# A change to a kernel

A Trainium2 kernel in raw Bass. Each change is traced through the code before it is run; then its result is given, and at the end why.

## The inputs

From the reference program:

~~~python
D_MODEL = 1024
BATCH = 1
SEQ = 256
DEPTH = 1
GRID_W = 64
CTX_LEN = 256
HEAD_DIM = 64
ATTN_HEADS = 8
ATTN_KV_HEADS = 2
GQA_GROUP = ATTN_HEADS // ATTN_KV_HEADS
RET_HEADS = 8
ATTN_WIDTH = ATTN_HEADS * HEAD_DIM
KV_WIDTH = ATTN_KV_HEADS * HEAD_DIM
RET_WIDTH = RET_HEADS * HEAD_DIM
MIX_WIDTH = ATTN_WIDTH + RET_WIDTH
IN_PROJ_WIDTH = ATTN_WIDTH + 2 * KV_WIDTH + 4 * RET_WIDTH
SPLITS = (ATTN_WIDTH, ATTN_WIDTH + KV_WIDTH, ATTN_WIDTH + 2 * KV_WIDTH,
          ATTN_WIDTH + 2 * KV_WIDTH + RET_WIDTH, ATTN_WIDTH + 2 * KV_WIDTH + 2 * RET_WIDTH,
          ATTN_WIDTH + 2 * KV_WIDTH + 3 * RET_WIDTH)
FFN_HIDDEN = -(-8 * D_MODEL // (3 * 256)) * 256
N_MOD = 6
QBLOCK = 128
RET_CHUNK = 128
ROPE_BASE = 10000.0
ATTN_SCALE = HEAD_DIM ** -0.5
EPS = 1e-6
D_MIX = D_MODEL
HGRN_W = D_MIX // 2
CONV_W = D_MIX - HGRN_W
HGRN_HEADS = 4
HGRN_DV = HGRN_W // HGRN_HEADS
HGRN_DK = 128
HGRN_F = HGRN_HEADS * HGRN_DK
CONV_GROUPS = 8
CONV_K = 3
CHUNK = 64
def setup_inputs(seed=0):
    out = dict(first_inputs(seed))
    for name, value in second_inputs(seed + 1).items():
        if name != "x":
            out[name + "_2"] = value
    return out
def setup_inputs(seed=0):
    import zlib
    import numpy as np
    out = dict(_drawn_inputs(seed))
    spreads = {}
    factors = {'g_post_mix': 2.733,
     'g_post_ffn': 2.841,
     'q_norm_g': 8.0,
     'k_norm_g': 8.0,
     'ffn1_norm_2': 5.902,
     'mix_norm_2': 2.919,
     'lb_param_2': 8.0,
     'hgrn_out_norm_2': 8.0,
     'xattn_norm_2': 8.0,
     'mem_norm_2': 8.0,
     'ffn2_norm_2': 24.046,
     'final_norm_2': 8.085}
    for name, (base, spread) in spreads.items():
        noise = np.random.default_rng([zlib.crc32(name.encode()), seed]).standard_normal(out[name].shape)
        drawn = base * np.exp(spread * noise) if base else spread * noise
        out[name] = __import__('jax').numpy.asarray(drawn.astype(out[name].dtype))
    for name, factor in factors.items():
        out[name] = (out[name] * factor).astype(out[name].dtype)
    return out
~~~

## The kernel

This version passes the check below. Parts that the changes do not touch are left out, as marked.

~~~python
from contextlib import ExitStack
import numpy as np
import concourse.bass as bass
from concourse import mybir
F32 = mybir.dt.float32
F32R = mybir.dt.float32r
I32 = mybir.dt.int32
ALU = mybir.AluOpType
ACT = mybir.ActivationFunctionType
AX = mybir.AxisListType
P = 128
T = 256
TB = T // P
D = 1024
KC = D // P
HD = 64
HEADS = 8
# ... lines 18 to 20 left out
FFN = 2816
UP = FFN // 256
HG_HEADS = 4
MEM_HEADS = 4
MEM_HD = D // MEM_HEADS
EPS = 1e-6
UNIT = 2048
# ... lines 28 to 45 stand in the diff
N_MOD = 24
# ... lines 47 to 54 stand in the diff
    for _ in range(MODS_BEHIND.get(_v, 0)):
# ... lines 56 to 61 left out
def mods_behind(v):
    u = RAW_AT[("w", v)] + 1
    mods = []
    while STREAM[u][0] == "mod":
# ... lines 66 to 78 stand in the diff
_at = 0
# ... lines 80 to 92 left out
def shape_constants():
    i = np.arange(P, dtype=np.float32)
    ident = np.eye(P, dtype=np.float32)
# ... lines 96 to 101 left out
    rows = lambda a: np.broadcast_to(a, (P, a.shape[-1]))
    ctx_dist = np.stack([T - 1 - i, T - 1 - (i + P), i, i + P], axis=1)
    inv = (10000.0 ** (-np.arange(HD // 4, dtype=np.float32) / (HD // 4))).astype(np.float32)
    row, col = np.floor(t / 64), t % 64
# ... lines 106 to 127 left out
    def streamed(self, name, bank):
        self.of[name] = (bank, self.fills[bank], None)
        self.fills[bank] += 1
    def signalled(self, name, bank):
        self.of[name] = (bank, self.fills[bank], self.signals[bank])
        self.fills[bank] += 1
        self.signals[bank] += 1
FIRST_T = [(stage, 2 * half + e) for half in range(2) for stage in ("xT", "ctxT") for e in range(2)]
def plan_banks():
    plan = BankPlan()
# ... lines 138 to 146 left out
        for tb in range(TB):
# ... lines 148 to 153 left out
        for tb in range(TB):
# ... lines 155 to 170 left out
    for tb in range(TB):
# ... lines 172 to 175 left out
    for tb in range(TB):
        plan.streamed(("qr", tb), 1 + tb)
    plan.signalled(("kaT", 0), 0)
    for tb in range(TB):
        plan.streamed(("gr", tb), 5 + tb)
    for q in range(2):
        plan.signalled(("qaT", q), 3 + q)
    for q in range(2):
# ... lines 184 to 193 stand in the diff
    plan.streamed(("ret", 1), 2)
    for r in range(HEADS):
        plan.signalled(("ret_scores", r), 1 + 2 * (r % 2))
    for c in range(2):
        for tb in range(TB):
# ... lines 199 to 206 left out
    values(1, [5, 7])
# ... lines 208 to 213 stand in the diff
            plan.streamed((part, tb), bank)
# ... lines 215 to 226 left out
    for blk in range(TB):
        plan.signalled(("decay", LEVELS, blk), [4, 7][blk])
# ... lines 229 to 234 stand in the diff
        for tb in range(TB):
            plan.streamed(("mix2_out", tb, c), tb * 2 + c)
    four_transposes("xattT")
    for c in range(2):
# ... lines 239 to 244 stand in the diff
        plan.signalled(("mprobsT", h), 5 + h % 2)
    for half in range(2):
        for tb in range(TB):
# ... lines 248 to 250 left out
        for tb in range(TB):
# ... lines 252 to 255 left out
def two_blocks_kernel(nc, io):
    plan = plan_banks()
# ... lines 258 to 260 left out
    def sem(name):
        if name not in named:
            named[name] = sems.enter_context(nc.semaphore(name))
        return named[name]
    with sems, stack:
        def sb(name, shape, dt=F32):
            return stack.enter_context(nc.sbuf_tensor(name, shape, dt))
        raw = sb("raw", [P, RING, UNIT])
        w_hi = sb("w_hi", [P, RING, UNIT], F32R)
        w_lo = sb("w_lo", [P, RING, UNIT], F32R)
# ... lines 271 to 276 left out
        memT_hi = over.enter_context(nc.sbuf_tensor("memT_hi", [P, KC, T], F32R))
        over.close()
        rows = sb("rows", [P, TB, D])
        memT_lo = sb("memT_lo", [P, KC, T], F32R)
        memKT = sb("memKT", [P, KC, T])
        memV = sb("memV", [P, TB, D])
# ... lines 283 to 292 left out
        mod_row = sb("mod_row", [P, 512])
# ... lines 294 to 298 left out
        ident = fixed[:, 0:P]
        ones = fixed[:, P:2 * P]
        def col(name, a=0, b=None):
            lo, hi = COLS[name]
            return cols[:, lo + a:(lo + b if b is not None else hi)]
# ... lines 304 to 338 left out
        krn = carve(at, TB, 512); y_mix = carve(at, TB, D); at += 1024
        qrn = carve(at, TB, 512); at += 1024
# ... lines 341 to 346 stand in the diff
        silu_gr = carve(at, TB, 512); tables = carve(at, 4, TB * HD); at += 1024
# ... lines 348 to 357 left out
        row_inv = sb("row_inv", [P, 16])
# ... lines 359 to 371 left out
        silu_zg = carve(at, TB, 512); at += 1024
# ... lines 373 to 379 stand in the diff
        qk_dec = [xn[:, b, :] for b in range(2)]
        mq = carve(0, TB, D)
        mqT = carve(2048, KC, T)
        mprobs = carve(4096, 2, T)
        mprobsT = carve(4608, 2, 4 * P)
        bank = [stack.enter_context(nc.psum_tensor(f"bank{b}", [P, 512], F32)) for b in range(8)]
        bank_full = [sem(f"bank{b}_full") for b in range(8)]
        bank_read = [sem(f"bank{b}_read") for b in range(8)]
        raw_ready = [sem(f"raw_ready{s}") for s in range(RING)]
        mod_used = sem("mod_used")
        hi_ready = sem("hi_ready")
        split_ready = sem("split_ready")
        split_used = sem("split_used")
        def free(eng, name):
            b, k, _ = plan.of[name]
            if k:
                eng.wait_ge(bank_read[b], k)
            return bank[b]
        def filled(eng, name):
            b, _, s = plan.of[name]
            eng.wait_ge(bank_full[b], s + 1)
            return bank[b]
        def read_out(eng, name):
            b, k, _ = plan.of[name]
            eng.wait_ge(bank_read[b], k + 1)
        def bank_of(name):
            return bank[plan.of[name][0]]
# ... lines 407 to 410 left out
        def raw_free(sp, u):
            kind, n = STREAM[u - RING]
            if kind == "w":
                sp.wait_ge(split_ready, n + 1)
# ... lines 415 to 418 left out
        def over_heads(ap, n, d):
            return ap.unsqueeze(1).to_broadcast([P, n, d])
        def product_done(eng, name, c):
# ... lines 422 to 428 stand in the diff
        def x_added(name, tb):
            return lambda eng: [read_out(eng, (*name, tb, c)) for c in range(2)]
# ... lines 431 to 433 left out
        def _(sp):
# ... lines 435 to 437 left out
            sp.dma_start(cols[:], io["cols"]).then_inc(sem("cols_loaded"), 16)
            sp.dma_start(fixed[:], io["fixed"]).then_inc(sem("fixed_loaded"), 16)
            for u in range(HEAD_UNITS):
                if u >= RING:
                    raw_free(sp, u)
                sp.dma_start(raw[:, u % RING, :], io["weights"][u]).then_inc(raw_ready[u % RING], 16)
# ... lines 444 to 446 left out
            for u in range(HEAD_UNITS, HEAD_UNITS + RING):
                raw_free(sp, u)
                sp.dma_start(raw[:, u % RING, :], io["weights"][u]).then_inc(raw_ready[u % RING], 16)
            assert first % RING == 0
            with sp.Fori(0, first // RING - 1) as i:
                for j in range(RING):
                    u0 = HEAD_UNITS + RING + j
                    sp.wait_ge(split_ready, i * RING + (W_REG + j + 1))
                    sp.dma_start(raw[:, u0 % RING, :], io["weights"][bass.ds(i * RING + u0, 1)].rearrange("a p n -> (a p) n"))\
                        .then_inc(raw_ready[u0 % RING], 16)
            for tb in range(TB):
                sp.wait_ge(sem("out_ready"), tb + 1)
                sp.dma_start(io["out"][tb], xn[:, tb, :]).then_inc(sem("stored"), 16)
            sp.wait_ge(sem("stored"), 16 * TB)
        @block.scalar
        def _(act):
            def high_part(v_slot, u_slot, loads, used, waits=True):
# ... lines 464 to 468 left out
            def split_to(n):
                while split[0] < min(n, N_W):
                    v = split[0]
                    u = RAW_AT[("w", v)]
                    high_part(v % RING, u % RING, 16 * (u // RING + 1), v - RING + 1, v >= RING)
                    split[0] += 1
            def used(v):
                act.wait_ge(split_used, v + 1)
# ... lines 477 to 482 left out
            def norm_stats(src, ready):
                ready(act)
                n = norms[0]
                norms[0] += 1
                if n:
                    act.wait_ge(sem("norm_rstd"), n)
                act.activation(squares_out[0], src[:, 0, :], ACT.Square, accum_out=ssq[:, 0:1]).then_inc(sem("norm_ss_a"), 1)
                act.wait_ge(sem("norm_ss_a"), n + 1)
                act.wait_ge(sem("norm_ss_v"), n + 1)
                act.activation(rms[:, :], ssq[:, :], ACT.Sqrt, scale=1.0 / D, bias=eps[:, 0:1]).then_inc(sem("norm_rms"), 1)
                act.wait_ge(sem("norm_rstd"), n + 1)
            squares_out = [memV[:, 0, :]]
            def norm_scale(src, dst):
                act.activation(dst[:, 0, :], src[:, 0, :], ACT.Copy, scale=rstd[:, 0:1]).then_inc(sem("xn_a"), 1)
            def split_T(stage, gain=None, shifted=False, hi=hT_hi, n=4, qs=None, first=0):
                for q in qs or range(n):
# ... lines 499 to 507 left out
                    else:
                        act.activation(hi[:, 2 * q, :], b[:, 0:T], ACT.Copy, scale=gain[:, 2 * q:2 * q + 1])
                        act.activation(hi[:, 2 * q + 1, :], b[:, T:2 * T], ACT.Copy, scale=gain[:, 2 * q + 1:2 * q + 2])\
                            .then_inc(sem("T_hi"), 1)
# ... lines 512 to 517 stand in the diff
                    filled(act, ("modT", g - 1))
# ... lines 519 to 521 left out
            act.activation(silu_c[:, :, 0:2], col("cond").rearrange("p (k c) -> p k c", c=2), ACT.Silu).then_inc(sem("silu_c"), 1)
            act.activation(lg_rows[:, :], col("decay_rows"), ACT.Exp).then_inc(sem("lg_exp"), 1)
            act.activation(lg_pairs[:, :], col("decay_pairs"), ACT.Exp).then_inc(sem("lg_exp"), 1)
            norm_stats(x, lambda e: e.wait_ge(sem("x_loaded"), 16))
            norm_scale(x, xn)
            norm_stats(ctx_in, lambda e: e.wait_ge(sem("ctx_loaded"), 16))
# ... lines 528 to 536 left out
            for fb in range(2):
                for jb in range(TB):
                    a = act.activation(ctx_decay[:, 2 * fb + jb, :], lg_rows[:, 8 * fb:8 * fb + 8], ACT.Exp,
                                       scale=c1("ctx_dist", 2 * fb + jb, 2 * fb + jb + 1))
                    a.then_inc(sem("ctx_decay"), 1)
            norm_stats(mem_in, lambda e: e.wait_ge(sem("mem_loaded"), 16))
# ... lines 543 to 588 left out
            ins.then_inc(read_sem(("kaT", 0)), 1)
# ... lines 590 to 596 stand in the diff
            for tb in range(TB):
# ... lines 598 to 606 stand in the diff
                if r >= 2:
                    read_out(act, ("ret_scores", r - 2))
                act.activation(decay_mats[r % 2], decay_arg, ACT.Exp).then_inc(sem("decay_mat"), 1)
            def query_decays(r):
                if r:
                    act.wait_ge(sem("q_decayed"), r)
# ... lines 613 to 639 stand in the diff
                    decays(0)
# ... lines 641 to 643 left out
            act.wait_ge(sem("att_step"), 2 * HEADS)
# ... lines 645 to 647 left out
            for r in range(2, HEADS):
# ... lines 649 to 660 stand in the diff
            for tb in range(TB):
                act.wait_ge(sem("ret_centred"), tb + 1)
                act.activation(probs[:, tb, :], xn[:, tb, 512:1024], ACT.Square).then_inc(sem("ret_sq"), 1)
# ... lines 664 to 691 left out
            def ffn(f):
                up, dn = W_UP[f], W_DN[f]
                def silu_gate(c, before):
                    act.wait_ge(split_used, before)
                    for tb in range(TB):
                        act.activation(gate[:, c % 3, tb, :], bank[(c % 3) * 2 + tb][:, 0:256], ACT.Silu,
                                       scale=rstd[:, tb:tb + 1] if f else 1.0)\
# ... lines 699 to 728 left out
            def pre_norm(stage, ready, gain, following):
                split_to(following + 2)
                split_T(stage, gain)
                norm_stats(x, ready)
                split_to(following + 3)
# ... lines 734 to 742 left out
            post_norm(("down", 0), 1)
# ... lines 744 to 758 stand in the diff
            act.wait_ge(sem("lb_diff"), 1)
# ... lines 760 to 816 left out
            act.wait_ge(sem("hgrn_ss"), TB)
# ... lines 818 to 829 stand in the diff
                for q in (2 * c, 2 * c + 1):
# ... lines 831 to 836 stand in the diff
                    act.wait_ge(sem("neg_max"), 16 + s + 1)
                    if h:
                        filled(act, ("mprobsT", h - 1))
# ... lines 840 to 851 stand in the diff
            norm_stats(x, x_added(("down", 2), 0))
        @block.vector
        def _(dve):
# ... lines 855 to 862 left out
            def low_part(v_slot, u_slot, count, n=slice(0, UNIT), last=True):
                dve.wait_ge(hi_ready, count)
                ins = dve.tensor_tensor(w_lo[:, v_slot, n], raw[:, u_slot, n], w_hi[:, v_slot, n].bitcast(F32), ALU.subtract)
                if last:
                    ins.then_inc(split_ready, 1)
            def low_to(n):
                while lows[0] < min(n, N_W):
                    v = lows[0]
                    low_part(v % RING, RAW_AT[("w", v)] % RING, v + 1)
                    lows[0] += 1
# ... lines 873 to 876 left out
            def norm_stats(src, ready):
                ready(dve)
                n = norms[0]
                norms[0] += 1
                dve.tensor_tensor_reduce(out=squares_out[0], in0=src[:, 1, :], in1=src[:, 1, :], scale=1.0, scalar=0.0,
                                         op0=ALU.mult, op1=ALU.add, accum_out=ssq[:, 1:2]).then_inc(sem("norm_ss_v"), 1)
                dve.wait_ge(sem("norm_rms"), n + 1)
                dve.reciprocal(rstd[:, :], rms[:, :]).then_inc(sem("norm_rstd"), 1)
                dve.wait_ge(sem("norm_rstd"), n + 1)
# ... lines 886 to 891 left out
                def whole(name, shift, hi, lo):
                    a, s = shift
                    b = filled(dve, name)
                    buf = shift_buf(shifts[0])
                    if shifts[0] >= 2:
                        read_out(dve, shifted_names[shifts[0] - 2])
                    for e in range(2):
                        k = 2 * name[1] + e
                        ins = dve.tensor_scalar(buf[:, e, :], b[:, e * T:(e + 1) * T], a[:, k:k + 1], s[:, k:k + 1],
                                                ALU.mult, ALU.add)
                    ins.then_inc(sem("full_T"), 1)
                    shifted_names.append(name)
                    shifts[0] += 1
# ... lines 905 to 1065 left out
            def negative_max(s, name, n, scale):
                b = filled(dve, name)
                chain(dve.reduce_max(row_max[:, s:s + 1], b[:, 0:n], AX.X))
                dve.tensor_scalar(row_max[:, s:s + 1], row_max[:, s:s + 1], -scale, None, ALU.mult).then_inc(sem("neg_max"), 1)
# ... lines 1070 to 1076 stand in the diff
                filled(dve, ("krT", 1))
                for tb in range(TB):
# ... lines 1079 to 1091 stand in the diff
                    mod_columns(2)
                if s in (2 * HEADS - 3, 2 * HEADS - 1):
                    decay_of((s - (2 * HEADS - 3)) // 2)
            for r in range(HEADS):
# ... lines 1096 to 1112 left out
                                                   op0=ALU.mult, op1=ALU.mult)
# ... lines 1114 to 1121 stand in the diff
                    chain(dve.tensor_tensor(gain_col[:, 1, :], mod[:, 40:48, 0], col("g_post_ffn"), ALU.mult))
                    dve.tensor_tensor(a_ffn[:, :], a_ffn[:, :], col("g_pre_ffn"), ALU.mult)
                if r in (3, 5):
                    g = (r - 3) // 2
                    dve.tensor_tensor(gain_diag[g].rearrange("p (k t) -> p k t", t=P), over_heads(ident, KC, P),
                                      heads_bc(gain_col[:, g, :], KC, P), ALU.mult).then_inc(sem("gain_diag"), 1)
                if r == 1:
                    for tb in range(TB):
                        hi_seen[0] += 1
                        dve.wait_ge(sem("T_hi"), hi_seen[0])
# ... lines 1132 to 1138 stand in the diff
                chain(dve.reduce_sum(row_max[:, tb * 8:tb * 8 + 8], heads(b[:, :]), AX.X))
# ... lines 1140 to 1184 left out
            def pre_norm(stage, ready, gain, following):
                split_T(stage, gain)
                low_to(following + 2)
                norm_stats(x, ready)
                low_to(following + 3)
# ... lines 1190 to 1242 left out
            pre_norm("ffn1T", x_added(("down", 0), 1), col("ffn1_norm"), W_UP[1])
# ... lines 1244 to 1250 stand in the diff
            dve.wait_ge(sem("lb_exp"), 1)
# ... lines 1252 to 1306 left out
            for level in range(LEVELS + 1):
# ... lines 1308 to 1317 left out
                if level == 4:
                    dve.wait_ge(split_used, W_IN2 + 10)
# ... lines 1320 to 1347 left out
            split_T("mix2oT", n=2)
# ... lines 1349 to 1360 stand in the diff
            inv = row_inv[:, 0:8].rearrange("p (h b) -> p h b", b=TB)
# ... lines 1362 to 1376 left out
            dve.wait_ge(sem("final_loaded"), 16)
# ... lines 1378 to 1381 left out
        def _(pe):
            def three(out, hi, lo, rhi, rlo, start, stop):
                pe.matmul(out, hi, rhi, start=start, stop=False)
                pe.matmul(out, hi, rlo, start=False, stop=False)
                return pe.matmul(out, lo, rhi, start=False, stop=stop)
            def unit(v, ready, tiles, ks, n, first, last, before={}):
                pe.wait_ge(split_ready, ready)
# ... lines 1389 to 1398 left out
            def project(v, names, tiles=None, halves=(0, 1), ready=None):
                tiles = tiles or [(hT_hi, hT_lo, 0), (hT_hi, hT_lo, 1)]
                for n, half in enumerate(halves):
                    if ready:
                        ready(half)
                    if n == 0:
                        outs = [free(pe, name) for name in names]
                    unit(v + n, v + n + 1, [(*t, o) for t, o in zip(tiles, outs)], range(4 * half, 4 * half + 4), 512,
                         n == 0, n == 1)
# ... lines 1408 to 1495 left out
            for part, units, tiles in [("kr", 2, both), ("vr", 2, both), ("kava", 1, both), ("qa", 2, both[:2]), ("qr", 2, both[:2]),
                                       ("gr", 2, both[:2])]:
                for e in range(units):
# ... lines 1499 to 1519 left out
                    if j < 10:
# ... lines 1521 to 1539 stand in the diff
                    pe.wait_ge(split_ready, v + 1)
                    outs = [(free(pe, ("memV", c, tb)) if half == 0 else bank_of(("memV", c, tb))) for tb in range(TB)]
                    for tb in range(TB):
                        t = slice(tb * P, (tb + 1) * P)
                        for e in range(4):
                            k = 4 * half + e
                            w = slice(e * 512, (e + 1) * 512)
                            ins = three(outs[tb][:, :], memT_hi[:, k, t], memT_lo[:, k, t], w_hi[:, v % RING, w],
                                        w_lo[:, v % RING, w], k == 0, k == KC - 1)
# ... lines 1549 to 1558 stand in the diff
                    read_out(pe, (name, q))
            for q in range(4):
                read_out(pe, ("memT", q))
            def scores(s):
                h, tb = s // 2, s % 2
                j, kv = h % GROUP, h // GROUP
                b = free(pe, ("scores", s))
                pe.matmul(b[:, :], qaT[:, j, tb * P:(tb + 1) * P], kaT[:, kv, :],
                          start=True, stop=True).then_inc(full_sem(("scores", s)), 1)
            def weighted(s):
                h, tb = s // 2, s % 2
                kv = h // GROUP
                read_out(pe, ("probsT", s))
                j = h % GROUP
                b = free(pe, ("att", tb))
                for kb, tile in enumerate((2, 3, 0, 1)):
                    ins = pe.matmul(b[:, j * P:(j + 1) * P], kava[:, tile, kv * P:(kv + 1) * P],
                                    probsT[:, s % 2, kb * P:(kb + 1) * P], start=(h == 0 and kb == 0),
                                    stop=(h == HEADS - 1 and kb == 3))
                ins.then_inc(sem("att_step"), 1)
            def retained(r):
# ... lines 1580 to 1582 left out
                for ib in range(TB):
# ... lines 1584 to 1587 left out
                    for fb in range(2):
# ... lines 1589 to 1616 stand in the diff
# ... lines 1617 to 1619 left out
            def mix_out(half, c):
# ... lines 1621 to 1626 left out
            retention_scores(0)
# ... lines 1628 to 1634 stand in the diff
                if q % 2 == 0:
# ... lines 1636 to 1653 left out
            def ffn(f, stage):
# ... lines 1655 to 1684 left out
                def down(k):
                    pe.wait_ge(split_ready, dn + k + 1)
# ... lines 1687 to 1699 left out
                    ins.then_inc(split_used, 1)
# ... lines 1701 to 1704 left out
            def take(products, n):
                for _ in range(n):
                    next(products)
# ... lines 1708 to 1714 left out
            transpose_x("ffn1T", added(("down", 0)))
# ... lines 1716 to 1721 stand in the diff
            z(2, "zi")
# ... lines 1723 to 1796 left out
            for blk in range(TB):
# ... lines 1798 to 1803 left out
                        ins = pe.matmul(b[:, d], crossT[:, d], hv[:, 0, d], start=False, stop=True)
# ... lines 1805 to 1816 stand in the diff
                read_out(pe, ("mix2oT", q))
# ... lines 1818 to 1821 left out
            def mem_queries(c):
                for tb in range(TB):
                    read_out(pe, ("mq", tb, c))
                for q in (2 * c, 2 * c + 1):
                    transposes("mqT", mq, qs=[q])
            project(W_Q + 2, [("mq", tb, 1) for tb in range(TB)], ready=lambda half: mem_queries(0) if half else None)
            def mem_scores(h):
                for tb in range(TB):
                    b = free(pe, ("mscores", h, tb))
                    for e in range(2):
                        ins = pe.matmul(b[:, 0:T], mqT[:, 2 * h + e, tb * P:(tb + 1) * P], memKT[:, 2 * h + e, :],
                                        start=(e == 0), stop=(e == 1))
                    ins.then_inc(full_sem(("mscores", h, tb)), 1)
            def mem_weighted(h):
                read_out(pe, ("mprobsT", h))
                for tb in range(TB):
                    b = free(pe, ("matt", h // 2, tb))
                    for mb in range(TB):
                        ins = pe.matmul(b[:, (h % 2) * MEM_HD:(h % 2 + 1) * MEM_HD],
                                        mprobsT[:, h % 2, (mb * TB + tb) * P:(mb * TB + tb + 1) * P],
                                        memV[:, mb, h * MEM_HD:(h + 1) * MEM_HD], start=(mb == 0), stop=(mb == 1))
# ... lines 1843 to 1858 stand in the diff
                for mb in range(TB):
                    for tb in range(TB):
# ... lines 1861 to 1867 stand in the diff
            transposes("mattT", xn)
# ... lines 1869 to 1872 left out
def lay_out(a):
    f = lambda name: np.asarray(a[name])
    halves = lambda w: [w[512 * h:512 * h + 512].reshape(4, P, -1).transpose(1, 0, 2).reshape(P, UNIT) for h in range(2)]
    whole = lambda w: w.reshape(KC, P, 256).transpose(1, 0, 2).reshape(P, UNIT)
    def project(w, halves_order=(0, 1)):
        return [halves(w[:, c:c + 512])[h] for c in range(0, w.shape[1], 512) for h in halves_order]
# ... lines 1879 to 1884 left out
    cut = lambda w, at: w[:, at:at + 512]
# ... lines 1886 to 1892 stand in the diff
    w += [halves(w_out[:, c:c + 512])[h] for h in range(2) for c in range(0, D, 512)]
    w += values[0:2]
# ... lines 1895 to 1904 stand in the diff
    col = lambda v: v.reshape(-1, P).T
# ... lines 1906 to 1928 left out
def kernel(**inputs):
# ... lines 1930 to 1933 left out
    io = {name[3:]: nc.dram_tensor(name, v.shape, mybir.dt.from_np(v.dtype), kind="ExternalInput").ap()
# ... lines 1935 to 1940 left out
~~~

## The check

Each version is built for the chip and then run in the instruction-level simulator with its race detector on. The run must end, and the outputs must be finite and agree with the reference within bounds. A version can fail by a data race, a semaphore race, a deadlock, NaN or inf, wrong values, a read of memory that it has not written, or a refusal by the build. The simulator fills memory that was never written with NaN and refuses most reads of bytes that still belong to an earlier tile.

## Change 1, to the kernel above

~~~diff
--- before.py
+++ after.py
@@ -28,18 +28,22 @@
 RING = 3
 LEVELS = 7
 W_IN = 0
-W_KV = W_IN + 11
-W_OUT = W_KV + 4
+W_OUT = W_IN + 11
 W_V = [W_OUT + 4, 0]
 W_UP = [W_V[0] + 2, 0, 0]
 W_DN = [W_UP[0] + 2 * UP, 0, 0]
 W_V[1] = W_DN[0] + UP
 W_UP[1] = W_V[1] + 2
 W_DN[1] = W_UP[1] + 2 * UP
-W_IN2 = W_DN[1] + UP
+W_KEY = [W_DN[1] + UP, 0, 0, 0]
+W_IN2 = W_KEY[0] + 1
 W_OUT2 = W_IN2 + 14
-W_Q = W_OUT2 + 4
-W_O = W_Q + 4
+W_KEY[1] = W_OUT2 + 2
+W_OUT2B = W_KEY[1] + 1
+W_Q = W_OUT2B + 2
+W_KEY[2] = W_Q + 4
+W_KEY[3] = W_KEY[2] + 1
+W_O = W_KEY[3] + 1
 W_UP[2] = W_O + 4
 W_DN[2] = W_UP[2] + 2 * UP
 N_W = W_DN[2] + UP
@@ -47,8 +51,8 @@
 MOD_K = 8
 STREAM = [("mod", m) for m in range(6)] + [("w", W_IN), ("mod", 6), ("mod", 7), ("w", W_IN + 1)]
 MODS_BEHIND = {W_IN + 2: 2, W_IN + 3: 2, W_IN + 4: 2, W_IN + 5: 2, W_IN + 7: 1, W_IN + 8: 1, W_IN + 9: 1, W_IN + 10: 1,
-               W_KV: 2, W_KV + 1: 2}
-W_REG = W_OUT + RING + 1
+               W_OUT: 2, W_OUT + 1: 2}
+W_REG = W_OUT + 2
 _m = MOD_K
 for _v in range(W_IN + 2, W_REG):
     STREAM.append(("w", _v))
@@ -66,13 +70,9 @@
         mods.append(STREAM[u][1])
         u += 1
     return mods
-BEHIND_SCORES, BEHIND_WEIGHTED = 1, 2
-HEAD_QUANTA = 2
-KEY_STEPS = {6: 0, 11: 1}
-HIGH_STEPS = {0: W_KV + 2, 6: W_KV + 3, 11: W_OUT}
-LOW_STEPS = {1: (W_KV + 2, 0), 2: (W_KV + 2, 1), 7: (W_KV + 3, 0), 8: (W_KV + 3, 1), 12: (W_OUT, 0), 13: (W_OUT, 1)}
-HIGH_HEADS = {2: W_OUT + 1}
-LOW_HEADS = {2: W_OUT + 1}
+AHEAD = 3
+HIGH_STEPS = {0: W_OUT + 2}
+LOW_STEPS = {2: (W_OUT + 2, 0), 3: (W_OUT + 2, 1)}
 MOD_STEP, MOD_T_STEP = 1, 3
 VALUES_AHEAD = (13, 8)
 COLS = {}
@@ -184,10 +184,8 @@
         plan.signalled(("qrT", q), 3 + q)
     plan.signalled(("modT", 2), 7)
     for s in range(2 * HEADS):
-        plan.signalled(("scores", s), s % 2)
+        plan.signalled(("scores", s), [0, 1, 6][s % 3])
         plan.signalled(("probsT", s), 2)
-    for u in range(4):
-        plan.streamed(("memK", u), 6 + u % 2)
     plan.streamed(("att", 0), 4)
     plan.streamed(("att", 1), 5)
     plan.streamed(("ret", 0), 0)
@@ -208,6 +206,7 @@
     four_transposes("ffn1T", (4, 6, 2, 3))
     ffn(1)
     four_transposes("mix2T")
+    plan.streamed(("memK", 0), 3)
     for part, banks in [("zf", [0, 1]), ("zq", [2, 3]), ("zi", [0, 1]), ("zc", [2, 3]), ("zu", [0, 1]),
                         ("zb", [2, 3]), ("zg", [0, 1])]:
         for tb, bank in enumerate(banks):
@@ -229,6 +228,7 @@
     plan.signalled("cross", 5)
     for blk in range(TB):
         plan.signalled(("hgrn", blk), [4, 7][blk])
+    plan.streamed(("memK", 1), 4)
     plan.signalled(("mix2oT", 0), 6)
     plan.signalled(("mix2oT", 1), 5)
     for c in range(2):
@@ -239,6 +239,8 @@
         for tb in range(TB):
             plan.streamed(("mq", tb, c), tb * 2 + c)
     transposes("mqT", 4)
+    plan.streamed(("memK", 2), 1)
+    plan.streamed(("memK", 3), 3)
     for h in range(MEM_HEADS):
         for tb in range(TB):
             plan.signalled(("mscores", h, tb), [4, 7][tb])
@@ -341,6 +343,7 @@
         qan = carve(at, TB, 512); at += 1024
         k_fb = carve(at, 2, TB, 512)
         ret_p, probs = carve(at, 2, 2 * T), carve(at + 1024, 2, 512); at += 2048
+        prob_bufs = [probs[:, 0, :], probs[:, 1, :], krn[:, 0, :]]
         gain_diag = [krn.rearrange("p a n -> p (a n)"), qan.rearrange("p a n -> p (a n)")]
         decay_mats.append(probs[:, 0, 0:384])
         rope_a, rope_b = carve(at, 512), carve(at + 512, 512); probsT = carve(at, 2, 4 * P); at += 1024
@@ -373,7 +376,7 @@
         hkT, hqT = carve(at, 8 * P), carve(at + 1024, 8 * P); at += 2048
         scT = carve(at, 8 * P); at += 1024
         crossT = carve(at, 4 * P); at += 512
-        head_row = rows[:, 1, 0:512]
+        head_row = mod_row[:, 0:512]
         lb_p = carve(at, 2, 512); lb = carve(at + 1024, 512); one_lb = carve(at + 1536, 512); at += 2048
         hgrn_sq = lb_p[:, 0, :]
         level_mask = const2[:, (LEVELS + 2) * P:].rearrange("p (l t) -> p l t", t=P)
@@ -422,7 +425,7 @@
             if name[0] == "down" and c == 0:
                 eng.wait_ge(sem("down_half"), name[1] + 1)
                 return
-            last = {"mix_out": W_OUT + 2, "mix2_out": W_OUT2 + 2, "mem_out": W_O + 1}
+            last = {"mix_out": W_OUT + 2, "mix2_out": W_OUT2B, "mem_out": W_O + 1}
             step = {"mix_out": 1, "mix2_out": 1, "mem_out": 2}
             unit = W_DN[name[1]] + UP - 1 if name[0] == "down" else last[name[0]] + step[name[0]] * c
             eng.wait_ge(split_used, unit + 1)
@@ -512,6 +515,9 @@
             shifts = [0]
             def copy_out(name, dst, func=ACT.Copy, n=512, scale=1.0):
                 act.activation(dst, bank_of(name)[:, 0:n], func, scale=scale).then_inc(read_sem(name), 1)
+            def keys_out(u):
+                used(W_KEY[u])
+                copy_out(("memK", u), memKT[:, 2 * u:2 * u + 2, :].rearrange("p a t -> p (a t)"))
             def mod_row_out(g):
                 act.wait_ge(mod_used, MOD_K * (g + 1))
                 if g:
@@ -590,7 +596,7 @@
             used(W_IN + 8)
             for tb in range(TB):
                 copy_out(("qr", tb), staged[:, 2 + tb, :])
-            split_to(W_KV + 2)
+            split_to(W_OUT + 2)
             queries_out("qaT", qaT)
             act.wait_ge(sem("rope_done"), 6)
             used(W_IN + 10)
@@ -598,9 +604,9 @@
                 copy_out(("gr", tb), silu_gr[:, tb, :])
             def attention_probs(s):
                 act.wait_ge(sem("neg_max"), s + 1)
-                if s >= 2:
-                    filled(act, ("probsT", s - 2))
-                act.activation(probs[:, s % 2, :], bank_of(("scores", s))[:, :], ACT.Exp, scale=HD ** -0.5,
+                if s >= AHEAD:
+                    filled(act, ("probsT", s - AHEAD))
+                act.activation(prob_bufs[s % AHEAD], bank_of(("scores", s))[:, :], ACT.Exp, scale=HD ** -0.5,
                                bias=row_max[:, s:s + 1], accum_out=row_sum[:, s:s + 1]).then_inc(read_sem(("scores", s)), 1)
             def decays(r):
                 act.wait_ge(sem("decay_arg"), r + 1)
@@ -613,27 +619,22 @@
                 act.activation(q_dec[:, 0, :], c1("from_start"), ACT.Exp, scale=lg_pairs[:, r // 2:r // 2 + 1])
                 act.activation(q_dec[:, 1, :], c1("to_end"), ACT.Exp, scale=lg_pairs[:, 4 + r // 2:5 + r // 2])\
                     .then_inc(sem("q_dec"), 1)
-            def keys_out(u):
-                used(W_KV + u)
-                copy_out(("memK", u), memKT[:, 2 * u:2 * u + 2, :].rearrange("p a t -> p (a t)"))
             def values_out(c):
                 used(W_V[c] + 1)
                 for tb in range(TB):
                     copy_out(("memV", c, tb), memV[:, tb, c * 512:(c + 1) * 512])
-            attention_probs(0)
-            attention_probs(1)
+            for s in range(AHEAD):
+                attention_probs(s)
             queries_out("qrT", qrT)
             for s in range(2 * HEADS):
                 b = filled(act, ("probsT", s))
                 if s >= 2:
                     act.wait_ge(sem("att_step"), s - 1)
                 act.activation(probsT[:, s % 2, :], b[:, :], ACT.Copy).then_inc(read_sem(("probsT", s)), 1)
-                if s + 2 < 2 * HEADS:
-                    attention_probs(s + 2)
+                if s + AHEAD < 2 * HEADS:
+                    attention_probs(s + AHEAD)
                 if s in HIGH_STEPS:
                     split_to(HIGH_STEPS[s] + 1)
-                if s in KEY_STEPS:
-                    keys_out(KEY_STEPS[s])
                 if s == MOD_T_STEP - 1:
                     mod_row_out(2)
                 if s == 2 * HEADS - 2:
@@ -649,12 +650,6 @@
                 decays(r)
                 if r % 2 == 0:
                     query_decays(r)
-                if r == 2:
-                    keys_out(2)
-                if r in HIGH_HEADS:
-                    split_to(HIGH_HEADS[r] + 1)
-            keys_out(3)
-            split_to(W_OUT + 3)
             act.activation(silu_gr[:].rearrange("p a n -> p (a n)"), silu_gr[:].rearrange("p a n -> p (a n)"), ACT.Silu)\
                 .then_inc(sem("silu_gr"), 1)
             load_table(ACT.Sqrt)
@@ -744,15 +739,18 @@
             split_to(W_UP[1] + 1)
             pre_norm("ffn1T", x_added(("down", 0), 0), col("ffn1_norm"), W_UP[1])
             values_out(1)
-            act.dma_start(rows[:, 0, :], io["final_norm"].to_broadcast([P, D])).then_inc(sem("final_loaded"), 16)
             ffn(1)
-            split_to(W_IN2 + 2)
+            split_to(W_IN2 + 1)
             used(W_DN[1] + UP - 1)
             for dst, src, name in [(const2, io["const2"], "const2_loaded"),
                                    (lb_p.rearrange("p a n -> p (a n)"), io["lb_param"].to_broadcast([P, D]), "lb_loaded"),
                                    (head_row, io["hgrn_out_norm"].to_broadcast([P, 512]), "head_row_loaded")]:
                 act.dma_start(dst, src).then_inc(sem(name), 16)
-            pre_norm("mix2T", x_added(("down", 1), 0), col("mix_norm"), W_IN2)
+            split_T("mix2T", col("mix_norm"))
+            split_to(W_IN2 + 2)
+            norm_stats(x, x_added(("down", 1), 0))
+            keys_out(0)
+            split_to(W_IN2 + 3)
             act.wait_ge(sem("const2_loaded"), 16)
             act.activation(sums_r[:].rearrange("p l t -> p (l t)"), const2[:, 0:(LEVELS + 2) * P], ACT.Copy)\
                 .then_inc(sem("sums_ready"), 1)
@@ -818,12 +816,14 @@
             act.activation(head_rms[:, 0:8], head_ss[:, 0:8], ACT.Sqrt, scale=1.0 / P, bias=eps[:, 0:1])\
                 .then_inc(sem("hgrn_rms"), 1)
             split_T("mix2oT", n=2)
-            pre_norm("xattT", x_added(("mix2_out",), 0), col("xattn_norm"), W_OUT2 + 4)
+            keys_out(1)
+            split_to(W_OUT2B + 2)
+            pre_norm("xattT", x_added(("mix2_out",), 0), col("xattn_norm"), W_Q)
             load_table(ACT.Exp)
             split_to(W_Q + 4)
             for c in range(2):
                 if c:
-                    split_to(W_O + 2)
+                    split_to(W_KEY[2] + 1)
                 used(W_Q + 2 * c + 1)
                 for tb in range(TB):
                     copy_out(("mq", tb, c), mq[:, tb, c * 512:(c + 1) * 512], scale=rstd[:, tb:tb + 1])
@@ -831,6 +831,7 @@
                     b = filled(act, ("mqT", q))
                     act.activation(mqT[:, 2 * q:2 * q + 2, :].rearrange("p a t -> p (a t)"), b[:, :], ACT.Copy)\
                         .then_inc(read_sem(("mqT", q)), 1)
+            split_to(W_KEY[3] + 1)
             for h in range(MEM_HEADS):
                 for tb in range(TB):
                     s = TB * h + tb
@@ -840,12 +841,15 @@
                     act.activation(mprobs[:, tb, :], bank_of(("mscores", h, tb))[:, 0:T], ACT.Exp, scale=MEM_HD ** -0.5,
                                    bias=row_max[:, s:s + 1], accum_out=row_sum[:, s:s + 1])\
                         .then_inc(read_sem(("mscores", h, tb)), 1)
+                if h in (1, 2):
+                    keys_out(h + 1)
                 b = filled(act, ("mprobsT", h))
                 if h >= 2:
                     act.wait_ge(sem("matt_step"), h - 1)
                 act.activation(mprobsT[:, h % 2, :], b[:, :], ACT.Copy).then_inc(read_sem(("mprobsT", h)), 1)
-                if h == 0:
-                    split_to(W_O + 3)
+                if h < 3:
+                    split_to(W_O + h + 1)
+            act.dma_start(rows[:, 0, :], io["final_norm"].to_broadcast([P, D])).then_inc(sem("final_loaded"), 16)
             split_T("mattT")
             pre_norm("ffn2T", x_added(("mem_out",), 0), col("ffn2_norm"), W_O + 4)
             ffn(2)
@@ -1070,7 +1074,7 @@
             def normalise(s):
                 read_out(dve, ("scores", s))
                 chain(dve.reciprocal(row_inv[:, s:s + 1], row_sum[:, s:s + 1]))
-                dve.tensor_scalar(probs[:, s % 2, :], probs[:, s % 2, :], row_inv[:, s:s + 1], None, ALU.mult)\
+                dve.tensor_scalar(prob_bufs[s % AHEAD], prob_bufs[s % AHEAD], row_inv[:, s:s + 1], None, ALU.mult)\
                     .then_inc(sem("probs_ready"), 1)
             def retention_queries():
                 read_out(dve, ("qr", 1))
@@ -1079,13 +1083,13 @@
                     rope(staged[:, 2 + tb, :], c1("rope_cos", tb * HD, (tb + 1) * HD), c1("rope_sin", tb * HD, (tb + 1) * HD),
                          heads(qrn[:, tb, :]), HEADS, (krn[:, 0, :], krn[:, 1, :]))
             retention_queries()
-            low_to(W_KV + 2)
-            for s in range(2):
+            low_to(W_OUT + 2)
+            for s in range(AHEAD):
                 negative_max(s, ("scores", s), 512, HD ** -0.5)
             for s in range(2 * HEADS):
                 normalise(s)
-                if s + 2 < 2 * HEADS:
-                    negative_max(s + 2, ("scores", s + 2), 512, HD ** -0.5)
+                if s + AHEAD < 2 * HEADS:
+                    negative_max(s + AHEAD, ("scores", s + AHEAD), 512, HD ** -0.5)
                 if s in LOW_STEPS:
                     low_half(*LOW_STEPS[s])
                 if s == MOD_T_STEP + 1:
@@ -1114,8 +1118,6 @@
                 ins.then_inc(read_sem(("ret_scores", r)), 1)
                 if r + 2 < HEADS:
                     decay_of(r + 2)
-                if r in LOW_HEADS:
-                    low_to(LOW_HEADS[r] + 1)
                 if r == 3:
                     dve.tensor_tensor(gain_col[:, 0, :], mod[:, 16:24, 0], col("g_post_mix"), ALU.mult)
                     dve.tensor_scalar(a_ffn[:, :], mod[:, 32:40, 0], 1.0, None, ALU.add)
@@ -1132,7 +1134,6 @@
                         t = slice(tb * P, (tb + 1) * P)
                         dve.tensor_tensor(hT_lo[:, 0:4, t], bank_of(("att", tb))[:, :].rearrange("p (a t) -> p a t", t=P),
                                           hT_hi[:, 0:4, t].bitcast(F32), ALU.subtract).then_inc(read_sem(("att", tb)), 1)
-            low_to(W_OUT + 3)
             dve.wait_ge(sem("ret_step"), HEADS)
             for tb in range(TB):
                 b = bank_of(("ret", tb))
@@ -1244,7 +1245,10 @@
             ffn(1)
             low_to(W_IN2 + 1)
             add_to_x(("down", 1), 0.5)
-            pre_norm("mix2T", x_added(("down", 1), 1), col("mix_norm"), W_IN2)
+            split_T("mix2T", col("mix_norm"))
+            low_to(W_IN2 + 2)
+            norm_stats(x, x_added(("down", 1), 1))
+            low_to(W_IN2 + 3)
             dve.wait_ge(sem("lb_loaded"), 16)
             chain(dve.tensor_tensor(lb, lb_p[:, 0, :], lb_p[:, 1, :], ALU.max))
             dve.tensor_tensor(lb_p[:], lb_p[:], over_heads(lb, 2, 512), ALU.subtract).then_inc(sem("lb_diff"), 1)
@@ -1349,12 +1353,11 @@
             low_to(W_Q + 1)
             add_to_x(("mix2_out",))
             pre_norm("xattT", x_added(("mix2_out",), 1), col("xattn_norm"), W_Q)
-            low_to(W_O + 2)
+            low_to(W_KEY[2] + 1)
             for h in range(MEM_HEADS):
                 for tb in range(TB):
                     negative_max(TB * h + tb, ("mscores", h, tb), T, MEM_HD ** -0.5)
-                if h == 1:
-                    low_to(W_O + 3)
+                low_to(W_KEY[3] + 1 + h)
             for tb in range(TB):
                 read_out(dve, ("mscores", MEM_HEADS - 1, tb))
             chain(dve.reciprocal(row_inv[:, 0:8], row_sum[:, 0:8]))
@@ -1521,19 +1524,18 @@
                         for m in mods_behind(W_IN + j + 2):
                             mod_unit(m)
                     j += 1
-            def memory_products():
-                for u in range(4):
-                    v = W_KV + u
-                    pe.wait_ge(split_ready, v + 1)
-                    b = free(pe, ("memK", u))
-                    for i in range(2):
-                        for k in range(KC):
-                            w = slice(k * 256 + i * P, k * 256 + (i + 1) * P)
-                            ins = three(b[:, i * T:(i + 1) * T], w_hi[:, v % RING, w], w_lo[:, v % RING, w], memT_hi[:, k, :],
-                                        memT_lo[:, k, :], k == 0, k == KC - 1)
-                            if i == 1 and k == KC - 1:
-                                ins.then_inc(split_used, 1)
-                            yield
+            def key_products(u):
+                v = W_KEY[u]
+                pe.wait_ge(split_ready, v + 1)
+                b = free(pe, ("memK", u))
+                for i in range(2):
+                    for k in range(KC):
+                        w = slice(k * 256 + i * P, k * 256 + (i + 1) * P)
+                        ins = three(b[:, i * T:(i + 1) * T], w_hi[:, v % RING, w], w_lo[:, v % RING, w], memT_hi[:, k, :],
+                                    memT_lo[:, k, :], k == 0, k == KC - 1)
+                        if i == 1 and k == KC - 1:
+                            ins.then_inc(split_used, 1)
+                        yield
             def value_products(c):
                 for half in range(2):
                     v = W_V[c] + half
@@ -1549,10 +1551,6 @@
                             if tb == 1 and e == 3:
                                 ins.then_inc(split_used, 1)
                             yield
-            products = memory_products()
-            def fill(quanta):
-                for _ in range(quanta):
-                    next(products)
             pe.wait_ge(sem("keys_padded"), 1)
             for name, n in (("krT", 2), ("kaT", 1), ("qaT", 2)):
                 for q in range(n):
@@ -1589,28 +1587,27 @@
                         ins = pe.matmul(o, q_decayed[:, fb, ib * P:(ib + 1) * P], state[:, fb, r, :],
                                         start=False, stop=(fb == 1))
                 ins.then_inc(sem("ret_step"), 1)
-            scores(0)
-            scores(1)
+            for s in range(AHEAD):
+                scores(s)
             pe.wait_ge(sem("rope_done"), 8)
             transposes("qrT", qrn, 2)
             for s in range(2 * HEADS):
-                if s + 2 < 2 * HEADS:
-                    scores(s + 2)
-                fill(BEHIND_SCORES)
-                if s:
-                    weighted(s - 1)
-                fill(BEHIND_WEIGHTED)
+                if s + AHEAD < 2 * HEADS:
+                    scores(s + AHEAD)
+                if s >= 2:
+                    weighted(s - 2)
                 if s == MOD_STEP:
-                    for m in mods_behind(W_KV + 1):
+                    for m in mods_behind(W_OUT + 1):
                         mod_unit(m)
                 if s == MOD_T_STEP:
                     mod_T(2)
                 pe.wait_ge(sem("probs_ready"), s + 1)
                 b = free(pe, ("probsT", s))
                 for kb in range(4):
-                    ins = pe.transpose(b[:, kb * P:(kb + 1) * P], probs[:, s % 2, kb * P:(kb + 1) * P], ident)
+                    ins = pe.transpose(b[:, kb * P:(kb + 1) * P], prob_bufs[s % AHEAD][:, kb * P:(kb + 1) * P], ident)
                 ins.then_inc(full_sem(("probsT", s)), 1)
-            weighted(2 * HEADS - 1)
+            for s in (2 * HEADS - 2, 2 * HEADS - 1):
+                weighted(s)
             def retention_scores(r):
                 b = free(pe, ("ret_scores", r))
                 for jb in range(TB):
@@ -1628,7 +1625,6 @@
             for r in range(HEADS):
                 if r + 1 < HEADS:
                     retention_scores(r + 1)
-                fill(HEAD_QUANTA)
                 retained(r)
             mix_out(0, 0)
             for q in range(4):
@@ -1716,6 +1712,7 @@
             take(values, 16 - VALUES_AHEAD[1])
             ffn(1, "ffn1T")
             transpose_x("mix2T", added(("down", 1)))
+            take(key_products(0), 16)
             z = lambda k, part: project(W_IN2 + 2 * k, [(part, 0), (part, 1)], ready=input_ready("mix2T") if k == 0 else None)
             z(0, "zf")
             z(1, "zq")
@@ -1805,12 +1802,13 @@
                 ins.then_inc(full_sem(("hgrn", blk)), 1)
             pe.wait_ge(sem("conv_lo"), 2)
             def mix2_out(half, c):
-                v = W_OUT2 + 2 * (1 - half) + c
+                v = (W_OUT2 if half else W_OUT2B) + c
                 outs = [(free(pe, ("mix2_out", tb, c)) if half == 1 else bank_of(("mix2_out", tb, c))) for tb in range(TB)]
                 unit(v, v + 1, [(hT_hi, hT_lo, tb, outs[tb]) for tb in range(TB)], range(4 * half, 4 * half + 4), 512,
                      half == 1, half == 0)
             mix2_out(1, 0)
             mix2_out(1, 1)
+            take(key_products(1), 16)
             pe.wait_ge(sem("hgrn_out"), TB)
             transposes("mix2oT", xn, 2)
             for q in range(2):
@@ -1843,16 +1841,7 @@
                 ins.then_inc(sem("matt_step"), 1)
             for q in range(2):
                 read_out(pe, ("mqT", q))
-            mem_scores(0)
-            mem_queries(1)
-            for h in range(MEM_HEADS):
-                if h == 1:
-                    for q in range(2, 4):
-                        read_out(pe, ("mqT", q))
-                if h + 1 < MEM_HEADS:
-                    mem_scores(h + 1)
-                if h:
-                    mem_weighted(h - 1)
+            def probs_T(h):
                 for tb in range(TB):
                     read_out(pe, ("mscores", h, tb))
                 b = free(pe, ("mprobsT", h))
@@ -1861,7 +1850,33 @@
                         ins = pe.transpose(b[:, (mb * TB + tb) * P:(mb * TB + tb + 1) * P], mprobs[:, tb, mb * P:(mb + 1) * P],
                                            ident)
                 ins.then_inc(full_sem(("mprobsT", h)), 1)
-            mem_weighted(MEM_HEADS - 1)
+            keys = [key_products(u) for u in range(4)]
+            for u in range(2):
+                read_out(pe, ("memK", u))
+            mem_scores(0)
+            mem_queries(1)
+            take(keys[2], 10)
+            mem_scores(1)
+            probs_T(0)
+            take(keys[2], 6)
+            take(keys[3], 3)
+            for q in range(2, 4):
+                read_out(pe, ("mqT", q))
+            read_out(pe, ("memK", 2))
+            mem_scores(2)
+            for c in range(2):
+                for tb in range(TB):
+                    read_out(pe, ("memV", c, tb))
+            mem_weighted(0)
+            probs_T(1)
+            take(keys[3], 13)
+            mem_weighted(1)
+            read_out(pe, ("memK", 3))
+            mem_scores(3)
+            probs_T(2)
+            mem_weighted(2)
+            probs_T(3)
+            mem_weighted(3)
             for half in range(2):
                 for tb in range(TB):
                     read_out(pe, ("matt", half, tb))
@@ -1886,7 +1901,7 @@
     kr, vr, qa, qr, gr = (cut(w_in, at) for at in (1280, 1792, 0, 768, 2304))
     w = project(kr) + project(vr) + [whole(w_in[:, 512:768])] + project(qa) + project(qr) + project(gr)
     w_kv = f("w_kv_mem_2")[0]
-    w += [whole(w_kv[:, c:c + 256]) for c in range(0, D, 256)]
+    keys = [whole(w_kv[:, c:c + 256]) for c in range(0, D, 256)]
     values = project(w_kv[:, D:])
     w_out = f("w_out")[0]
     w_out = np.concatenate([w_out[:512].reshape(KV_HEADS, GROUP, HD, D).transpose(1, 0, 2, 3).reshape(512, D), w_out[512:]])
@@ -1895,10 +1910,12 @@
     w += swiglu(f("w_ffn_in")[0][:, :FFN], f("w_ffn_in")[0][:, FFN:], f("w_ffn_out")[0])
     w += values[2:4]
     w += swiglu(f("ffn1_gate_2")[0], f("ffn1_up_2")[0], f("ffn1_down_2")[0])
+    w += keys[0:1]
     for at in (512, 0, 1024, 2560, 3072, 2048, 1536):
         w += project(cut(w_in2, at))
-    w += [halves(f("w_out_2")[0][:, c:c + 512])[h] for h in (1, 0) for c in range(0, D, 512)]
-    w += project(f("w_q_mem_2")[0]) + project(f("w_o_mem_2")[0])
+    w_out2 = [halves(f("w_out_2")[0][:, c:c + 512])[h] for h in (1, 0) for c in range(0, D, 512)]
+    w += w_out2[0:2] + keys[1:2] + w_out2[2:4]
+    w += project(f("w_q_mem_2")[0]) + keys[2:4] + project(f("w_o_mem_2")[0])
     w += swiglu(f("ffn2_gate_2")[0], f("ffn2_up_2")[0], f("ffn2_down_2")[0])
     mods = [f("w_mod")[0][k * P:(k + 1) * P, g * UNIT:(g + 1) * UNIT] for g in range(N_MOD // MOD_K) for k in range(MOD_K)]
     units = {"w": w, "mod": mods}
~~~

### Trace

1. The diff in order.
 - Unit constants: key units leave the block after W_IN and become `W_KEY`. `W_REG` becomes 13.
 - `HIGH_STEPS`/`LOW_STEPS` shrink and `AHEAD = 3` appears.
 - Bank plan: scores use banks [0,1,6]; memK uses banks 3, 4, 1, 3.
 - `prob_bufs` adds `krn[:, 0, :]`. `head_row` moves from `rows` to `mod_row`.
 - ScalarE: `keys_out` is called at four new points and the `final_norm` DMA moves late.
 - VectorE: a three-deep score pipeline and new `low_to` counts.
 - TensorE: `key_products(u)`, the three-deep score loop and an unrolled memory-attention schedule.
 - `lay_out`: the weight order changes.

2. Do the numbers match the layout? W_OUT=11, W_V[0]=15, W_UP[0]=17, W_DN[0]=39, W_V[1]=50, W_UP[1]=52, W_DN[1]=74, W_KEY[0]=85, W_IN2=86, W_OUT2=100, W_KEY[1]=102, W_OUT2B=103, W_Q=105, W_KEY[2]=109, W_KEY[3]=110, W_O=111, W_UP[2]=115, N_W=148. `lay_out` appends 11, 4, 2, 33, 2, 33, one key, 14, `w_out2[0:2]`, one key, `w_out2[2:4]`, 4, two keys, 4, 33. These agree. `mix2_out` takes half 1 at 100+c and half 0 at 103+c, matching order (1, 0). `product_done` waits on 103+c, which is right.

3. Does the raw stream still close? `STREAM`'s first line and MODS_BEHIND together place 8+8+4+4=24 mods, the last four behind units 11 and 12, as before. The stream positions are w11=31, m20, m21, w12=34, m22, m23, w13=37. With W_REG=13, 135 units remain, a multiple of 3. In the Fori, taking HEAD_UNITS as 37, j=0 reloads the slot of w13 and waits split_ready 14 = W_REG+1. TensorE calls `mods_behind(W_OUT + 1)`, unit 12, at step 1. Consistent.

4. Unit 13 is split at step 0. `split_to(14)` waits split_used 11, and unit 10 was used by gr. Its load needs w12 split, and VectorE runs `low_to(13)` first. `low_half(13, 0)` and `low_half(13, 1)` follow at steps 2 and 3. The removed `split_to(W_OUT + 3)` asked for 14 units, exactly what is now present. Closed.

5. Can the score pipeline deadlock or overwrite? `scores(2)` in bank 6 waits for gr tb 1 to be read; ScalarE copies gr before `attention_probs(0)`. In a middle trip, s=5, TensorE issues scores(8) in bank 6 after scores(5) is read, weighted(3), then probsT(5). ScalarE at s=5 waits att_step 4, which weighted(3) raises. Last trip: weighted(13), transpose 15, then weighted(14) and weighted(15), so att_step reaches 16. probsT slot s%2 is overwritten only after weighted(s-2). Closed.

6. Is `krn[:, 0, :]` free? `retention_queries()` uses both krn halves as rope scratch on VectorE, before `negative_max(2)`. ScalarE writes the third buffer only after neg_max 3. Each later write follows `filled(("probsT", s - 3))`. `gain_diag[0]`, the same bytes, is written at r=3, after the attention. Closed.

7. Does step 15 moving to `probs[:, 0, :]` meet `decay_mats.append(probs[:, 0, 0:384])`? `decays(0)` runs on ScalarE at s=14, while transpose 15 may still read that buffer. If the appended entry were index 0, this would be a race. The list's first definition and `decays(1)` are left out. `append` onto a list made earlier fits index 1, where a write after probsT 15 is filled is ordered. The printed lines show no fault.

8. Bank order after attention: scores 13, 14 and 15 lie in banks 1, 6 and 0. `ret_scores 0` (bank 1) and `ret 0` (bank 0) come later in both the plan and TensorE's order, and `free` waits for the reads. Closed.

9. Who keeps memT_hi alive? It is allocated in `over`, which closes before `rows`, so `rows` may take its bytes. `head_row` has left `rows`, and the DMA to `rows[:, 0, :]` now follows `keys_out(3)`, which waits split_used for unit 110. `mod_row` is last needed by modT 2; its DMA comes after unit 84 is used. Other uses of `rows` and `mod_row` are not printed.

10. Key 0: ScalarE splits 85 and 86, and VectorE does `low_to(87)`. `split_T("mix2T")` runs on ScalarE before `keys_out(0)` reads bank 3; key 0 waits split_ready 86. `keys_out(0)` waits split_used 86; then `split_to(89)` needs unit 85 used. zf uses banks 0 and 1; zq waits for bank 3's read. No cycle.

11. Key 1: TensorE waits split_ready 103 before transposing mix2oT, while ScalarE sits in `split_T("mix2oT")`. Unit 102 must therefore be split in lines 760 to 816 and 1252 to 1347, which are left out. The ring can hold 100, 101 and 102 once 99 is used. Afterwards `split_to(105)` needs 100 and 101 used, and `pre_norm` needs 102 and 103. Bank 4 follows hgrn 0 and differs from open banks 0 to 3. The printed part closes.

12. Memory attention. ScalarE: `split_to(110)`, mqT 2 and 3, `split_to(111)`, then heads. TensorE takes keys[2] after `mem_queries(1)` and mq reads of bank 1; split_ready 110 comes from `low_to(110)`. It issues scores(1), probs_T(0), six more quanta, then three of keys[3], needing 111. VectorE's h=0 `low_to(111)` follows only scores 0, so it is met. ScalarE at h=1 does its exps, then `keys_out(2)` with unit 109 used. TensorE then runs scores(2), weighted(0), probs_T(1), and 13 quanta. At h=2, `keys_out(3)` finds unit 110 used, and scores(3) follows. VectorE's counts 112, 113 and 114 follow ScalarE's `split_to(W_O + h + 1)`; unit 113 needs 110 used. At the last head, mprobsT 3 waits matt_step 2, supplied by weighted(1). Acyclic.

13. Generators: quanta are 16, 16, 10+6 and 3+13, each total 16, so no StopIteration. `keys_out(u)` writes memKT 2u and 2u+1, read by `mem_scores(u)` after a read_out. The partial key 3 group in bank 3 is separate from mscores banks 4 and 7. The matt banks are left out; `free` orders reuse in plan order.

14. The Trainium skill's PSUM page says a start clears has_written bits across the bank and quadrants. In `key_products`, i=1 starts only after i=0 finished, so no open partial is lost.

15. Every printed dependency closes. The riskiest new access is step 15's use of probs 0 next to the decay matrix, ordered if index 1 holds it by the filled probsT 15 wait; next is unit 102's readiness before mix2oT. Neither is shown to fail, so the forecast is a pass.

Verdict before the run: it passes the check (chance of passing: 72 in 100).

### Result

The version passed the check. It also gave the right result on a Trainium2 chip.

## Why change 1 passed

A near version deadlocked:

~~~text
DeadlockException: Deadlock detected!
simulate(): machine quiescent with 26 timeline(s) still parked — deadlock:
  core 0 I-132: parked on SemWait { wait: SyncWait { sync_type: semaphore, id: 119, ant_name: Some("mod_used"), wait_mode: sem_ge_imm, wait_value: Some(23), wait_reg: None }, receive_overhead_ns: 0 }
  core 0 I-1575: parked on SemWait { wait: SyncWait { sync_type: semaphore, id: 103, ant_name: Some("bank3_full"), wait_mode: sem_ge_imm, wait_value: Some(5), wait_reg: None }, receive_overhead_ns: 7 }
[cut]
~~~

From that version to this one:

~~~diff
--- before.py
+++ after.py
@@ -185,5 +185,5 @@
     plan.signalled(("modT", 2), 7)
     for s in range(2 * HEADS):
-        plan.signalled(("scores", s), [0, 1, 3][s % 3])
+        plan.signalled(("scores", s), [0, 1, 6][s % 3])
         plan.signalled(("probsT", s), 2)
     plan.streamed(("att", 0), 4)
~~~

The easiest place to break is the third score block issued ahead. TensorE runs `for s in range(AHEAD): scores(s)` and only then `transposes("qrT", qrn, 2)`, but the plan enters `plan.signalled(("qrT", q), 3 + q)` before the scores. `free` waits for the reads of every earlier planned user of the bank. With `[0, 1, 6][s % 3]`, `scores(2)` waits in bank 6 for `("gr", 1)`, which ScalarE copies before `attention_probs(0)`. Both depend only on work issued earlier.

The near version put `scores(2)` in bank 3, behind `("qrT", 0)`. TensorE then waits for a read of a transpose that stands after the wait in its own queue. Its message fits: a timeline is parked on `bank3_full` at 5, likely VectorE in `negative_max(2, ...)`, since neither `("qrT", 0)` nor the third score block is produced. The `mod_used` wait for 23 is likely the raw load that needs mod 22 used. That unit is issued at `s == MOD_STEP`, which TensorE never reaches. The rule, that plan order on a bank must agree with issue order, comes from the code.

The trace in hindsight. The forecast was right. Step 5 decided it: `scores(2)` waits in bank 6 for gr, already copied. It did not set the planned `qrT` banks against the issue order, so it closed the wait without naming the risk.
Step 4, "asked for 14 units": the removed line stood with `W_OUT` at 15, so it asked for 18, four of them key units; 14 is the new count.
Step 11, "`pre_norm` needs 102 and 103": it ends with `split_to(108)`, whose last unit is 107, so 104 must be used too.
Steps 7, 9, 11 and 13 rested partly on left-out lines: the decay list, other users of `rows` and `mod_row`, the readiness of unit 102, the matt banks. The pass settles these for the simulator, and the chip run gave the right result.

To carry over. When a change issues more blocks ahead through a bank plan, compare for each early block the users planned before it on its bank with the engine's issue order. A planned predecessor that the same engine issues later is a deadlock.
